# A change to a kernel

A Trainium2 kernel in Tile. Each change is traced through the code before it is run; then its result is given, and at the end why.

## The inputs

From the reference program:

~~~python
D_MODEL = 2048
BATCH = 1
SEQ = 256
DEPTH = 1
N_MEM = 256
RET_HEADS = 8
RET_QK_DIM = 128
RET_V_DIM = 256
D_RET_QK = RET_HEADS * RET_QK_DIM
D_RET_V = RET_HEADS * RET_V_DIM
RET_CHUNK = 128
RNN_WIDTH = D_MODEL
RNN_BLOCKS = 16
RNN_BLOCK = RNN_WIDTH // RNN_BLOCKS
RNN_CONV = 4
RG_C = 8.0
XA_HEADS = 4
XA_HEAD_DIM = D_MODEL // XA_HEADS
D_FF = 5632
FFN_CONV = 3
ROPE_BASE = 10000.0
NORM_EPS = 1e-6
GN_EPS = 1e-5
MAX_POS_OFFSET = 1024
kernel_name = "hybrid_retention_rglru_gated_merge"
~~~

The reference program's inputs, by name, type and shape:

~~~text
x: float32 [1, 256, 2048]
mem: float32 [1, 256, 2048]
positions: int32 [1, 256]
norm_mix_w: float32 [1, 2048]
w_in: float32 [1, 2048, 14336]
ret_gn_w: float32 [1, 2048]
rnn_conv_w: float32 [1, 4, 2048]
rnn_conv_b: float32 [1, 2048]
rg_w_a: float32 [1, 16, 128, 128]
rg_b_a: float32 [1, 2048]
rg_w_x: float32 [1, 16, 128, 128]
rg_b_x: float32 [1, 2048]
rg_lambda: float32 [1, 2048]
w_proj_ret: float32 [1, 2048, 2048]
w_proj_rnn: float32 [1, 2048, 2048]
w_mix_out: float32 [1, 2048, 2048]
norm_xa_w: float32 [1, 2048]
norm_mem_w: float32 [1, 2048]
xa_w_q: float32 [1, 2048, 2048]
xa_w_k: float32 [1, 2048, 2048]
xa_w_v: float32 [1, 2048, 2048]
xa_w_o: float32 [1, 2048, 2048]
norm_ffn_w: float32 [1, 2048]
ffn_w_up: float32 [1, 2048, 11264]
ffn_conv_w: float32 [1, 3, 11264]
ffn_conv_b: float32 [1, 11264]
ffn_w_down: float32 [1, 5632, 2048]
final_norm_w: float32 [2048]
~~~

## The kernel

This version passes the check below. Parts that the changes do not touch are left out, as marked.

~~~python
from contextlib import ExitStack, nullcontext
import numpy as np
import concourse.bass as bass
import concourse.tile as tile
from concourse import mybir
from concourse._compat import with_exitstack
F32 = mybir.dt.float32
F32R = mybir.dt.float32r
I32 = mybir.dt.int32
U16 = mybir.dt.uint16
AF = mybir.ActivationFunctionType
ALU = mybir.AluOpType
AX = mybir.AxisListType
P = 128
D = 2048
S = 256
NT = D // P
HEADS = 8
DK = 128
DV = 256
XH = 4
XD = D // XH
FF = 5632
NF = FF // P
BW = 512
KC = 4
KH = 2
RAW_BUFS = 3
PART_BUFS = 6
AHEAD = 2
WARM = 7
FREE = 300
RG_WAIT = 3
EPS = 1e-6
GN_EPS = 1e-5
FF_PARTS = [4, 4, 3]
EARLY = [2, 2, 4, 4, 4]
O_Q, O_K, O_V, O_G = 0, 1024, 2048, 4096
O_XR, O_YR, O_GA, O_GB = 6144, 8192, 10240, 12288
C_INVF, C_SIGN, C_DEC = 0, 1, 2
C_WIDTH = C_DEC + HEADS * S
def constants():
    c = np.zeros((P, C_WIDTH), np.float32)
    half = DK // 2
    inv = np.float32(10000.0) ** (
        -np.arange(half, dtype=np.float32) * np.float32(2.0) / np.float32(DK)
    )
    c[:, C_INVF] = np.concatenate([inv, inv])
    c[:, C_SIGN] = np.where(np.arange(P) < half, 1.0, -1.0)
    rel = np.arange(S, dtype=np.float64)[None, :] - np.arange(P, dtype=np.float64)[:, None]
    for h in range(HEADS):
        lg = np.log1p(-(2.0 ** (-5.0 - h)))
        dec = np.where(rel >= 0, np.exp(lg * np.maximum(rel, 0.0)), 0.0) * DK**-0.5
        c[:, C_DEC + h * S : C_DEC + (h + 1) * S] = dec
    return c
def weight_plan():
    plan = []
    for g in range(2):
        for c in (O_Q, O_K):
            plan += [("w_in", 0, NT, c + g * BW), ("w_in", 0, NT, O_V + g * 1024 + (c == O_K) * BW)]
        plan += [("w_in", 0, NT, O_G + g * 1024 + b * BW) for b in range(2)]
    for b in range(4):
        plan += [("w_in", 0, NT, c + b * BW) for c in (O_XR, O_YR)]
    gates = [("w_in", 0, NT, O_GB + b * BW) for b in range(4)]
    sums = [("w_proj_rnn", 0, NT, b * BW) for b in range(4)]
    plan += [gates[0]] + [one for b in range(3) for one in (gates[b + 1], sums[b])] + [sums[3]]
    for b in range(4):
        plan += [("w_in", 0, NT, O_GA + b * BW), ("w_proj_ret", 0, NT, b * BW)]
    plan += [("w_mix_out", 0, NT, b * BW) for b in range(4)]
    plan += [(w, 0, NT, b * BW) for b in range(4) for w in ("xa_w_k", "xa_w_q")]
    plan += [(w, 0, NT, b * BW) for w in ("xa_w_v", "xa_w_o") for b in range(4)]
    for kind, *a in ff_plan():
        if kind == "down":
            plan += [("ffn_w_down", a[0] * BW, 4 * a[1], b * BW) for b in range(4)]
        else:
            plan.append(("ffn_w_up", 0, NT, (0 if kind == "gate" else FF) + a[0] * BW))
    return plan
def gate_up_at():
    return [w for w, *_ in weight_plan()].index("ffn_w_up")
def ff_plan():
    out, b0 = [], 0
    for nb_ in FF_PARTS:
        ups = [(kind, b) for b in range(b0, b0 + nb_) for kind in ("gate", "value")]
        if b0:
            ups[1:1] = [("down",) + before]
        out += ups
        before = (b0, nb_)
        b0 += nb_
    return out + [("down",) + before]
def pieces(i, nk):
    sizes = EARLY if i < 2 else [KC] * (nk // KC)
    return [(sum(sizes[:j]), n) for j, n in enumerate(sizes)]
def in_turn(products):
    return [c for o in products for c in o[:-1]] + [o[-1] for o in products]
def weight_stream():
    out = [
        [(w, row + k * P, n, c) for k, n in pieces(i, nk)]
        for i, (w, row, nk, c) in enumerate(weight_plan())
    ]
    out[:2] = [[one for pair in zip(*out[:2]) for one in pair]]
    out[-4:-1] = [in_turn(out[-4:-1])]
    for w in ("w_mix_out", "xa_w_o"):
        i = [c[0][0] for c in out].index(w)
        out[i : i + 2] = [in_turn(out[i : i + 2])]
    return [one for chunks in out for one in chunks]
def chunk(inputs, name, row, n, c):
    w = np.asarray(inputs[name])[0][row : row + n * P, c : c + BW].reshape(n, P, BW)
    return w.transpose(1, 0, 2)
def weights_in_order(inputs):
    out = [chunk(inputs, *one).reshape(-1) for one in weight_stream()[1:]]
    return np.concatenate(out)
@with_exitstack
def hybrid_layer(
    ctx: ExitStack,
    tc: tile.TileContext,
    x: bass.AP,
# ... lines 117 to 127 left out
    out: bass.AP,
):
    nc = tc.nc
    act, dve, pe, pool, sp = nc.scalar, nc.vector, nc.tensor, nc.gpsimd, nc.sync
    cp = ctx.enter_context(tc.tile_pool(name="cp", bufs=1))
    wp = ctx.enter_context(tc.tile_pool(name="wp", bufs=2))
    bp = ctx.enter_context(tc.tile_pool(name="bp", bufs=27))
    tp = ctx.enter_context(tc.tile_pool(name="tp", bufs=10))
    sp_ = ctx.enter_context(tc.tile_pool(name="sp", bufs=2))
    pm = ctx.enter_context(tc.tile_pool(name="pm", bufs=3, space=bass.MemoryType.PSUM))
    px = ctx.enter_context(tc.tile_pool(name="px", bufs=2, space=bass.MemoryType.PSUM))
    count = [0]
    def nm(s):
        count[0] += 1
        return f"{s}_{count[0]}"
    def big(shape, dt=F32, s="b"):
        return bp.tile(shape, dt, tag="big", name=nm(s))
    def tmp(s="t"):
        return tp.tile([P, 2, S], F32, tag="tmp", name=nm(s))
    def acc():
        return pm.tile([P, 2, BW], F32, tag="acc", name=nm("acc"))
    def small(shape=(P, 2, S)):
        return px.tile(list(shape), F32, tag="sm", name=nm("sm"))
    def load_rows(src, c, cs=slice(0, BW), t=None):
        if t is None:
            t = big([P, 2, BW], s="nat")
        rows = src[0].rearrange("(t p) d -> p t d", p=P)
        sp.dma_start(out=t[:, :, cs], in_=rows[:, :, c * BW + cs.start : c * BW + cs.stop])
        return t
    def load(out, in_, pin):
        i = sp.dma_start(out=out, in_=in_)
        if pin:
            tc.keep_in_program_order(i)
    def load_half(src, i):
        t = big([P, 2 * BW], s="nat")
        load(t, src[0, i // 2 * P : (i // 2 + 1) * P, i % 2 * 2 * BW : (i % 2 + 1) * 2 * BW], src is x)
        return t
    NF2 = 2 * NF
    pa = cp.tile([P, P], F32, name="pa")
    pb = cp.tile([P, 80], F32, name="pb")
    pf = cp.tile([P, 4, NF2], F32, name="pf")
    cid = cp.tile([P, C_DEC], F32, name="cid")
    invf = cid[:, C_INVF : C_INVF + 1]
    sign = cid[:, C_SIGN : C_SIGN + 1]
    ones = cp.tile([P, P], F32, name="ones")
    dve.memset(ones, 1.0)
    mhalf = cp.tile([P, 8], F32, name="mhalf")
    dve.memset(mhalf, -0.5)
    early = sp_.tile([P, 1], F32, tag="pt3", bufs=2, name="early")
    act.activation(early, ones[:, 0:1], AF.Identity, scale=ones[:, 1:2])
    warm = px.tile([P, 2, S], F32, tag="sm", name="warm")
    for _ in range(WARM):
        pe.matmul(warm[:, 0, 0:P], ones, ones, start=True, stop=True)
    def mm(*a, **k):
        tc.keep_in_program_order(pe.matmul(*a, **k))
    plan = weight_plan()
    stream = weight_stream()
    ahead, taken, gemms = [], [0], [0]
    xin = []
    def load_x(n):
        while len(xin) < n:
            xin.append(load_half(x, len(xin)))
    at, scale0, split = [0], [], []
    landed = []
    def behind_of(t, by):
        tc.keep_in_program_order(pool.tensor_copy(t[:, 0, 0:1], by))
    behind = []
    in_order = {len(EARLY) * 2 + sum(a[2] // KC for a in plan[2 : gate_up_at() + 1]) + 1}
    def prefetch(n):
        while len(ahead) < n and taken[0] < len(stream):
            i = taken[0]
            name, row, nk, c = stream[i]
            taken[0] += 1
            if i == 0:
                both = wp.tile([P, KC, BW], F32, tag="raw", bufs=RAW_BUFS, name=nm("raw"))
                flat = both.rearrange("p k n -> p (k n)")[:, 0 : NT + KH * (S + BW)]
                cut = NT + S + BW
                for cs in (slice(0, cut), slice(cut, NT + KH * (S + BW))):
                    load(flat[:, cs], head[:, cs], True)
                both = flat[:, NT:].rearrange("p (k n) -> p k n", k=KH)
                scale0.append(flat[:, 0:NT])
                landed.append(flat[:, 0:1])
                raw = both[:, :, S:]
                xs.raw.append(both[:, :, 0:S])
            else:
                size = nk * P * BW
                src = wall[at[0] : at[0] + size].rearrange("(p k n) -> p k n", p=P, k=nk)
                at[0] += size
            if i == 0:
                pass
            elif i < 4:
                raw = big([P, KH, BW], s="raw")
                if i == 1:
                    landed.append(raw[:, 0, 0:1])
                elif i == 2:
                    behind_of(raw, landed[0])
                    tc.keep_in_program_order(pool.tensor_copy(pa[:, 0:NT], scale0[0]))
            else:
                raw = wp.tile([P, KC, BW], F32, tag="raw", bufs=RAW_BUFS, name=nm("raw"))
            k2 = row // (KH * P)
            early = i < 2 * len(EARLY)
            own = early and i % 2 == 0
            cuts = () if i == 0 else range(0, nk + 1, KH) if i < 6 else (0, nk)
            if own:
                xs.load(k2 + 1)
            for a, b in zip(cuts, cuts[1:]):
                with tc.issue_after(behind[-1]) if i in in_order else nullcontext():
                    load(raw[:, a:b, :], src[:, a:b, :], early)
                if own and a == 0:
                    xs.load(k2 + nk // KH)
            if i >= 6:
                load_x(min(4, 2 * i - 11))
            if i == 8:
                load(cid, consts[:, 0:C_DEC], True)
                load(pa[:, 16:P], by_feature[:, 16:P], True)
                load(pb, by_feature[:, P : P + 80], True)
            if i == 13:
                load(pf.rearrange("p a n -> p (a n)"), by_feature[:, P + 80 :], True)
            if i in (8, 9):
                for b in (2 * i - 16, 2 * i - 15):
                    sum_squares(xin[b], ss0, b)
            parts = []
            for k in range(0, nk, KH):
                if own:
                    xs[k2 + k // KH]
                hi = wp.tile([P, KH, BW], F32R, tag="hi", bufs=PART_BUFS, name=nm("hi"))
                lo = wp.tile([P, KH, BW], F32R, tag="lo", bufs=PART_BUFS, name=nm("lo"))
                for cs in (slice(k, k + 1), slice(k + 1, k + 2)) if i < 4 else (slice(k, k + KH),):
                    ds = slice(cs.start - k, cs.stop - k)
                    if i == 0 and cs.start == 0:
                        dve.tensor_copy(hi[:, ds], raw[:, cs, :])
                    else:
                        act.copy(hi[:, ds], raw[:, cs, :])
                    with tc.issue_after(split[cs.start]) if i == 0 else nullcontext():
                        dve.tensor_tensor(
                            out=lo[:, ds], in0=raw[:, cs, :], in1=hi[:, ds].bitcast(F32), op=ALU.subtract
                        )
                parts.append((hi, lo))
            ahead.append(((row, c), parts))
    pending, step = [], [0]
    def later(n, fn):
        pending.append((step[0] + n + 1, fn))
    def chunks(nk, w, row, c):
        i = gemms[0]
        assert plan[i] == (w, row, nk, c), (i, w, row, nk, c)
        gemms[0] += 1
        for k, n in pieces(i, nk):
            prefetch(1)
            (r_, c_), parts = ahead.pop(0)
            assert (r_, c_) == (row + k * P, c)
            prefetch(AHEAD)
            yield k, n, parts
            step[0] += 1
            due = [p for p in pending if p[0] <= step[0]]
            pending[:] = [p for p in pending if p[0] > step[0]]
            for _, fn in due:
                fn()
    def ended(steps):
        for a in steps:
            pass
        return a
    def products_n(o, sx, hi, lo, tt, start, stop):
        h = sx[:, tt * P : (tt + 1) * P]
        l = sx[:, S + tt * P : S + (tt + 1) * P]
        mm(o, h, hi, start=start, stop=False)
        mm(o, l, hi, start=False, stop=False)
        yield
        mm(o, h, lo, start=False, stop=stop)
        yield
    def steps_n(w, row, st, nk, col):
        a = acc()
        first = gemms[0] == 0
        for k0, n, parts in chunks(nk, w, row, col):
            def tile_(tt, kk):
                k = k0 + kk
                hi, lo = (t[:, kk % KH, :] for t in parts[kk // KH])
                return products_n(a[:, tt, :], st[k // 2][:, k % 2, :], hi, lo, tt, k == 0, k == nk - 1)
            if first and k0 == 0:
                for kk in range(n):
                    for _ in zip(*(tile_(tt, kk) for tt in range(2))):
                        pass
            else:
                for tt in range(2):
                    for kk in range(n):
                        for _ in tile_(tt, kk):
                            pass
                    if tt == 0 and isinstance(st, Pairs):
                        st[min(NT, k0 + 3 * n) // 2 - 1]
            yield a
    def gemm_n(*args):
        return ended(steps_n(*args))
    def product(o, l, r, start, stop):
        for i, (a, b) in enumerate(((l[0], r[0]), (l[0], r[1]), (l[1], r[0]))):
            mm(o, a, b, start=start and i == 0, stop=stop and i == 2, skip_group_check=True)
    def halves(t, j, cs=slice(0, S)):
        return t[:, j, cs], t[:, j, S + cs.start : S + cs.stop]
    def by_dma(rows, then, wait=1, pin=False):
        planes = big([P, 2, 2, BW], U16, s="pl")
        turned_ = big([P, 2, 4, S], U16, s="pt")
        words = rows.bitcast(U16).rearrange("p t (n h) -> p t h n", h=2)
        for tt in range(2):
            with tc.high_priority(FREE):
                act.copy(planes[:, tt], words[:, tt])
            turning = sp.dma_start_transpose(
                out=turned_.rearrange("p h f s -> p (h f) s")[:, :, tt * P : (tt + 1) * P],
                in_=planes[:, tt].rearrange("p h n -> p (h n)"),
            )
            if pin:
                behind.append(turning.ins)
        def join():
            f = big([P, 4, S], s="f")
            halves_ = f.bitcast(U16).rearrange("p f (s h) -> p h f s", h=2)
            for tt in range(2):
                cs = slice(tt * P, (tt + 1) * P)
                act.copy(halves_[:, :, :, cs], turned_[:, :, :, cs])
            then(f)
        later(wait, join)
    def turned_rows(a, r, then, wait=1, urgent=True):
        rows = big([P, 2, BW], s="rows")
        with tc.high_priority(FREE) if urgent else nullcontext():
            for tt in range(2):
                if r is None:
                    dve.tensor_copy(rows[:, tt, :], a[:, tt, :])
                else:
                    dve.tensor_scalar_mul(rows[:, tt, :], a[:, tt, :], r[:, tt : tt + 1])
        by_dma(rows, then, wait)
    def split_pair(src, scale=None):
        t = big([P, 2, BW], F32R, s="s")
        if scale is None:
            act.copy(t[:, :, 0:S], src)
            dve.tensor_tensor(out=t[:, :, S:BW], in0=src, in1=t[:, :, 0:S].bitcast(F32), op=ALU.subtract)
        else:
            act.mul(t[:, :, 0:S], src, scale)
            dve.scalar_tensor_tensor(
                out=t[:, :, S:BW], in0=src, scalar=scale, in1=t[:, :, 0:S].bitcast(F32),
                op0=ALU.mult, op1=ALU.subtract,
            )
        return t
    def split_rows(a, r):
        hi, lo = (big([P, 2, BW], F32R, s="v") for _ in range(2))
        for tt in range(2):
            c = r[:, tt : tt + 1]
            act.mul(hi[:, tt, :], a[:, tt, :], c)
            dve.scalar_tensor_tensor(
                out=lo[:, tt, :], in0=a[:, tt, :], scalar=c, in1=hi[:, tt, :].bitcast(F32),
                op0=ALU.mult, op1=ALU.subtract,
            )
        return hi, lo
    def split_cols(src, wcol):
        t = big([P, 2, BW], F32R, s="s")
        for j in range(2):
            act.activation(t[:, j, 0:S], src[:, j, :], AF.Identity, scale=wcol(j))
            low = dve.scalar_tensor_tensor(
                out=t[:, j, S:BW], in0=src[:, j, :], scalar=wcol(j), in1=t[:, j, 0:S].bitcast(F32),
                op0=ALU.mult, op1=ALU.subtract,
            )
            if len(split) < KH:
                split.append(low.ins)
        return t
    half_rs0 = cp.tile([P, 2], F32, name="half_rs0")
    def col(t, base):
        return lambda i: t[:, base + i : base + i + 1]
    p_cb = col(pa, 80)
    def p_mix(i):
        return (scale0[0] if i < KH else pa)[:, i : i + 1]
    def p_cw(i, t):
        return pa[:, 16 + i * 16 + t : 17 + i * 16 + t]
    p_xa, p_mem, p_ffn = (col(pb, b) for b in (32, 48, 64))
    def sum_squares(rows, ss, i):
        tc.keep_in_program_order(act.activation(rows, rows, AF.Square, accum_out=ss[:, i // 2, i % 2 : i % 2 + 1]))
    def sums():
        return sp_.tile([P, 2, 4], F32, tag="ss0", name=nm("ss"))
    def rstd_rows(ss):
        var = sp_.tile([P, 2], F32, tag="var", name=nm("var"))
        dve.tensor_reduce(out=var, in_=ss, axis=AX.X, op=ALU.add)
        return rsqrt_small(var, 2, 1.0 / D, EPS)
    ss0 = sums()[:, :, 0:2]
    def rsqrt_small(ap, n, scale, eps):
        v = sp_.tile([P, n], F32, tag="rv", bufs=4, name=nm("rv"))
        dve.tensor_scalar(out=v, in0=ap, scalar1=scale, scalar2=eps, op0=ALU.mult, op1=ALU.add)
        o = sp_.tile([P, n], F32, tag="ro", bufs=5, name=nm("ro"))
        pool.tensor_tensor(out=o, in0=v, in1=mhalf[:, 0:n], op=ALU.pow)
        return o
    class Pairs(list):
        def __init__(self, src, wcol, more):
            self.src, self.wcol, self.more, self.raw = src, wcol, more, []
        def load(self, n):
            while len(self.raw) < n:
                k2 = len(self.raw)
                many = 1 if k2 < 2 else 2
                t = big([P, 2 * many, S], s="xt")
                src = self.src[:, 2 * k2 : 2 * (k2 + many), :]
                if self is xs and k2 == 2:
                    behind_of(t, landed[1])
                load(t, src, self is xs)
                self.raw += [t[:, 2 * i : 2 * i + 2, :] for i in range(many)]
        def __getitem__(self, i):
            while len(self) <= i:
                k2 = len(self)
                self.load(min(NT // 2, k2 + self.more))
                self.append(split_cols(self.raw[k2], lambda j: self.wcol(2 * k2 + j)))
            return list.__getitem__(self, i)
    xs = Pairs(x_t, p_mix, 1)
    q_steps = steps_n("w_in", 0, xs, NT, O_Q)
    v_steps = steps_n("w_in", 0, xs, NT, O_V)
    for _ in EARLY[1:]:
# ... lines 434 to 441 left out
    cos = cp.tile([P, S], F32, name="cos")
    sin = cp.tile([P, S], F32, name="sin")
    TWO_PI = 2.0 * np.pi
# ... lines 445 to 447 left out
    MAGIC = 12582912.0
# ... lines 449 to 464 left out
    def rotated(q):
        cb = cos[:, None, :].to_broadcast([P, 2, S])
        ta, tb = tmp("ta"), tmp("tb")
        dve.tensor_tensor(out=ta, in0=q, in1=cb, op=ALU.mult)
        for lo_, hi_ in ((0, 64), (64, 128)):
            dve.tensor_tensor(
                out=tb[lo_:hi_], in0=q[64 - lo_ : 128 - lo_],
                in1=sin[64 - lo_ : 128 - lo_, None, :].to_broadcast([64, 2, S]), op=ALU.mult,
            )
        dve.tensor_add(ta, ta, tb)
        return split_pair(ta)
    ret, words = [], []
    def split_head(h):
        f = words[h // 2][:, 2 * (h % 2) : 2 * (h % 2) + 2, :]
        ret.append(split_cols(f, lambda j: half_gn[:, 2 * h + j : 2 * h + j + 1]))
    def retain(g, qr, kr, vs, dec, gates):
        stats = sp_.tile([P, 8, 2], F32, tag="mv", name=nm("mv"))
        raws = []
        def scores(hh):
# ... lines 484 to 488 left out
            pr_ = tp.tile([P, 384], F32, tag="pret", bufs=2, name=nm("pret"))
            dve.tensor_tensor(out=pr_[:, 0:S], in0=sc[:, 0:S], in1=dec[:, hh, :], op=ALU.mult)
            dve.tensor_tensor(out=pr_[:, S:384], in0=sc[:, S:384], in1=dec[:, hh, 0:P], op=ALU.mult)
            phi, plo = (tp.tile([P, 384], F32R, tag="tmp", name=nm("ps")) for _ in range(2))
# ... lines 493 to 495 left out
        def values(hh, phi, plo):
# ... lines 497 to 503 left out
            bn = sp_.tile([P, 2, 6], F32, tag="bn", name=nm("bn"))
# ... lines 505 to 524 left out
            def two_heads(i):
                rows = big([P, 2, BW], s="rows")
                for hh in (2 * i, 2 * i + 1):
                    for tt in range(2):
                        c = (hh % 2) * DV
                        act.mul(rows[:, tt, c : c + DV], raws[hh][:, tt, :], rstd[:, hh, tt : tt + 1])
                by_dma(rows, words.append, 4)
# ... lines 532 to 539 left out
            def rotate_both(f, o=turned[b]):
                o.append(rotated(f[:, 0:2, :]))
                later(0, lambda: o.append(rotated(f[:, 2:4, :])))
# ... lines 543 to 552 left out
        gates = []
# ... lines 554 to 562 left out
    def sm16(s):
        return cp.tile([P, 16], F32, name=s)
# ... lines 565 to 585 left out
    rnn = []
    def parts_of(src, copy, minus):
        hi, lo = (big(list(src.shape), F32R, s="rp") for _ in range(2))
        copy(hi, src)
        minus.tensor_tensor(out=lo, in0=src, in1=hi.bitcast(F32), op=ALU.subtract)
        return hi, lo
    def recur(b, wparts, xparts, xr, pr, aa, tt_, ti):
        for j in (2 * pr, 2 * pr + 1):
# ... lines 594 to 600 left out
            tr = tp.tile([P, S], F32, tag="tr", bufs=2, name=nm("tr"))
# ... lines 602 to 623 left out
    for b in range(4):
        rgw = big([P, 2, 4, P], s="rgw")
        for i, src in enumerate((rg_w_a, rg_w_x)):
            sp.dma_start(out=rgw[:, i], in_=src[0, 4 * b : 4 * b + 4].rearrange("g i j -> i g j"))
        xr, wparts = {}, []
        later(2, lambda wparts=wparts, rgw=rgw: wparts.extend(parts_of(rgw, pool.tensor_copy, pool)))
        def conv_x(f, b=b, xr=xr, wparts=wparts):
            xr[0] = big([P, 4, S], s="xr")
            for j in range(4):
# ... lines 633 to 635 left out
                for s in range(1, 4):
                    dve.scalar_tensor_tensor(
                        out=y[:, s:S], in0=z[:, 0 : S - s], scalar=p_cw(3 - s, t), in1=y[:, s:S],
                        op0=ALU.mult, op1=ALU.add,
                    )
            three, xparts = [], parts_of(xr[0], act.copy, dve)
            def both(pr):
                if pr == 0:
                    three.extend(big([P, 4, S], s=n) for n in ("aa", "tt", "ti"))
                recur(b, wparts, xparts, xr[0], pr, *three)
            for pr in range(2):
                later(RG_WAIT + pr, lambda pr=pr: both(pr))
        def gelu_y(f, xr=xr):
            for pr in range(2):
                y = f[:, 2 * pr : 2 * pr + 2, :]
                y2, th = tmp("y2"), tmp("yt")
                act.activation(y2, y, AF.Square)
                dve.tensor_scalar(out=y2, in0=y2, scalar1=0.044715 * K0, scalar2=K0, op0=ALU.mult, op1=ALU.add)
                dve.tensor_tensor(out=y2, in0=y2, in1=y, op=ALU.mult)
                act.activation(th, y2, AF.Tanh)
                dve.scalar_tensor_tensor(out=y, in0=th, scalar=1.0, in1=y, op0=ALU.add, op1=ALU.mult)
            for pr in range(2):
                o = tmp("rn")
                cs = slice(2 * pr, 2 * pr + 2)
                dve.tensor_tensor(out=o, in0=xr[0][:, cs, :], in1=f[:, cs, :], op=ALU.mult)
                rnn.append(split_pair(o, 0.5))
        turned_rows(gemm_n("w_in", 0, xs, NT, O_XR + b * BW), rs0, conv_x)
        turned_rows(gemm_n("w_in", 0, xs, NT, O_YR + b * BW), rs0, gelu_y, 6)
    def gate(c0, b):
        a = gemm_n("w_in", 0, xs, NT, c0 + b * BW)
        t = tp.tile([P, 2, BW], F32, tag="sig", bufs=2, name=nm("sig"))
        for tt in range(2):
            act.activation(t[:, tt, :], a[:, tt, :], AF.Tanh, scale=half_rs0[:, tt : tt + 1])
        return t
    def gated(t, w, st, b, o):
        z = gemm_n(w, 0, st, NT, b * BW)
        dve.scalar_tensor_tensor(out=o, in0=t, scalar=1.0, in1=z, op0=ALU.add, op1=ALU.mult)
        return o
    merged = []
    def turn_merged(f):
        for pr in range(2):
            merged.append(split_pair(f[:, 2 * pr : 2 * pr + 2, :], 0.5))
    mb, t = [], gate(O_GB, 0)
    for b in range(4):
        t, t_b = gate(O_GB, b + 1) if b < 3 else None, t
        mb.append(gated(t_b, "w_proj_rnn", rnn, b, big([P, 2, BW], s="mb")))
    for h in range(HEADS):
        later(h // 2, lambda h=h: split_head(h))
    for b in range(4):
        m = gated(gate(O_GA, b), "w_proj_ret", ret, b, big([P, 2, BW], s="m"))
        dve.tensor_add(m, m, mb[b])
        by_dma(m, turn_merged, 1 if b < 3 else 3)
    hrow = [load_rows(x, c) for c in range(4)]
    mnat = [load_half(mem, i) for i in range(4)]
    ms = Pairs(mem_t, p_mem, 3)
    def residual(w, st, out, wcol, steps=None):
        ss = sums()
        products = [steps_n(w, 0, st, NT, b * BW) for b in range(4)]
        for b in range(4):
            if steps:
                steps(b)
            if b == 0:
                for one in products[:2]:
                    for _ in range(NT // KC - 1):
                        next(one)
            h = hrow[b]
            dve.tensor_add(h, h, ended(products[b]))
            by_dma(h, lambda f, b=b: turn(f, b, out, wcol), 1 + (b == 1), b == 3 and steps is None)
            if b < 2:
                later(2 + b, lambda h=h, b=b: squares(h, ss, b))
            else:
                squares(h, ss, b)
        return ss
    def turn(f, b, out, wcol):
        for pr in range(2):
            out.append(split_cols(f[:, 2 * pr : 2 * pr + 2, :], lambda j: wcol(4 * b + 2 * pr + j)))
    def squares(y, ss, i):
        for tt in range(2):
            square(y[:, tt, :], ss[:, tt, i : i + 1])
    def square(y, o):
        junk = tp.tile([P, BW], F32, tag="tmp", name=nm("junk"))
        act.activation(junk[:, 0 : y.shape[1]], y, AF.Square, accum_out=o)
    rsms = []
    def memory_steps(b):
        if b == 0:
            ss = sums()[:, :, 0:2]
            for c in range(4):
                later(c, lambda c=c: sum_squares(mnat[c], ss, c))
            later(4, lambda: rsms.append(rstd_rows(ss)))
        if b == 2:
            ms.load(2)
            for k2 in range(4):
                later(2 + k2, lambda k2=k2: ms[k2])
    h1s = []
    ss1 = residual("w_mix_out", merged, h1s, p_xa, memory_steps)
    lscale = sp_.tile([P, 2], F32, tag="ls", name="lscale")
    dve.tensor_scalar_mul(lscale, rstd_rows(ss1), float(XD**-0.5))
    pTs, probs = [], []
    def softmax(b, q, k):
        lg = small()
        for tt in range(2):
# ... lines 737 to 741 left out
        mx, nb, sm, rsm = (sp_.tile([P, 2], F32, tag=f"sx{i}", name=nm("sx")) for i in range(4))
# ... lines 743 to 747 left out
        for tt in range(2):
# ... lines 749 to 753 left out
        for tt in range(2):
# ... lines 755 to 757 left out
    def split_block(f):
        return [split_pair(f[:, 2 * pr : 2 * pr + 2, :]) for pr in range(2)]
    def key_query(b):
        ks = []
        turned_rows(gemm_n("xa_w_k", 0, ms, NT, b * BW), rsms[0], lambda f: ks.extend(split_block(f)))
        def query(f):
            qs = split_block(f)
            later(1, lambda: softmax(b, qs, ks))
        turned_rows(gemm_n("xa_w_q", 0, h1s, NT, b * BW), None, query)
# ... lines 767 to 769 left out
    def attend(b, v):
        phi, plo = (tp.tile([P, 2, S], F32R, tag="tmp", name=nm("ps")) for _ in range(2))
        act.copy(phi, pTs[b])
        dve.tensor_tensor(out=plo, in0=pTs[b], in1=phi.bitcast(F32), op=ALU.subtract)
        a = acc()
        for tt in range(2):
            cs = slice(tt * P, (tt + 1) * P)
            for kt in range(2):
                product(
                    a[:, tt, :], (phi[:, kt, cs], plo[:, kt, cs]), [t[:, kt, :] for t in v], kt == 0, kt == 1
                )
        turned_rows(a, None, lambda f: osp.extend(split_block(f)))
    for b in range(XH):
        v = split_rows(gemm_n("xa_w_v", 0, ms, NT, b * BW), rsms[0])
        later(1, lambda b=b, v=v: attend(b, v))
# ... lines 785 to 787 left out
    def conv(z, t0, dst):
        for j in range(z.shape[1]):
            t = t0 + j
            y = dst[:, j, :]
            act.activation(y, z[:, j, :], AF.Identity, scale=pf[:, 2, t : t + 1], bias=pf[:, 3, t : t + 1])
            for s in range(1, 3):
                dve.scalar_tensor_tensor(
                    out=y[:, s:S], in0=z[:, j, 0 : S - s], scalar=pf[:, 2 - s, t : t + 1], in1=y[:, s:S],
                    op0=ALU.mult, op1=ALU.add,
                )
    def conv_up(c0, b, dst, then):
        def turned(f):
            conv(f, c0 // P + 4 * b, dst)
            then()
        turned_rows(gemm_n("ffn_w_up", 0, h2s, NT, c0 + b * BW), rs2, turned)
    def gate_up(gt, vl, hid):
        for pr in range(2):
            cs = slice(2 * pr, 2 * pr + 2)
            th, o = tmp("ft"), tmp("fo")
            act.activation(th, gt[:, cs, :], AF.Tanh, scale=0.5)
            dve.scalar_tensor_tensor(out=o, in0=th, scalar=1.0, in1=gt[:, cs, :], op0=ALU.add, op1=ALU.mult)
            dve.tensor_tensor(out=o, in0=o, in1=vl[:, cs, :], op=ALU.mult)
            hid.append(split_pair(o, 0.5))
    class Hidden:
        def __init__(self, hid, b0):
            self.hid, self.b0 = hid, b0
        def __getitem__(self, i):
            return self.hid[self.b0 + i // 2][i % 2]
    def down(b0, hid, n, final):
        steps = [steps_n("ffn_w_down", b0 * BW, hid, n, b * BW) for b in range(3 if final else 4)]
        if final:
            for st in steps:
                for _ in range(n // KC - 1):
                    next(st)
        for b, st in enumerate(steps):
            h = hrow[b]
            dve.tensor_add(h, h, ended(st))
            if final:
                finish(b)
        if final:
            last_down(b0, hid, n, 3)
    def last_down(b0, hid, n, b):
        h = hrow[b]
        half = sp_.tile([P, 1], F32, tag="half", bufs=1, name="half")
        dve.memset(half, 0.5)
        accs = [acc() for _ in range(3)]
        parts = [p for _, _, ps in chunks(n, "ffn_w_down", b0 * BW, b * BW) for p in ps]
        def total(o, tt, cs):
            for k in range(n):
                hi, lo = (t[:, k % KH, cs] for t in parts[k // KH])
                for _ in products_n(o, hid[k // 2][:, k % 2, :], hi, lo, tt, k == 0, k == n - 1):
                    pass
        for tt in range(2):
            last = big([P, BW + 1], s="last")
            before = sp_.tile([P, 1], F32, tag="pt3", bufs=2, name=nm("pt3"))
            if tt == 0:
                total(accs[0][:, 0, :], tt, slice(0, BW))
            for c in range(2):
                cs = slice(c * S, (c + 1) * S)
                o = accs[1 + c][:, 0, 0:S] if tt else accs[0][:, 0, cs]
                if tt:
                    total(o, tt, cs)
                y = last[:, c * S : (c + 1) * S + c]
                dve.tensor_add(last[:, cs], h[:, tt, cs], o)
                junk = tp.tile([P, S + 1], F32, tag="tr", bufs=2, name=nm("junk"))
                dve.scalar_tensor_tensor(
                    out=junk[:, 0 : S + c], in0=y, scalar=1.0 / D if c else 1.0, in1=y, op0=ALU.mult, op1=ALU.mult,
                    accum_out=ss3[:, tt, b + c : b + c + 1],
                )
                if c == 0:
                    dve.tensor_reduce(out=before, in_=ss3[:, tt, 0:4], axis=AX.X, op=ALU.add)
                    dve.tensor_scalar_add(before, before, EPS * D)
                    pool.tensor_tensor(out=last[:, BW : BW + 1], in0=before, in1=half, op=ALU.pow)
                    dve.tensor_tensor(out=last[:, cs], in0=last[:, cs], in1=wfin[1][:, 1, cs], op=ALU.mult)
            r = sp_.tile([P, 1], F32, tag="ro", bufs=5, name=nm("ro"))
            pool.tensor_tensor(out=r, in0=ss3[:, tt, 4:5], in1=mhalf[:, 0:1], op=ALU.pow)
            scaled = wp.tile([P, 4, BW], F32, tag="raw", bufs=RAW_BUFS, name=nm("out"))
            whole = scaled.rearrange("p c n -> p (c n)")
            for a in (0, S):
                dve.tensor_scalar_mul(scaled[:, 0, a : a + S], hrow[0][:, tt, a : a + S], r)
            act.mul(scaled[:, 1, :], hrow[1][:, tt, :], r)
            dve.tensor_scalar_mul(scaled[:, 2, :], hrow[2][:, tt, :], r)
            act.mul(scaled[:, 3, 0:S], last[:, 0:S], r)
            dve.scalar_tensor_tensor(
                out=scaled[:, 3, S:BW], in0=last[:, S:BW], scalar=r, in1=wfin[1][:, 1, S:BW],
                op0=ALU.mult, op1=ALU.mult,
            )
            for cs in (slice(0, S), slice(S, 2 * BW), slice(2 * BW, D)):
                sp.dma_start(out=out[0, tt * P : (tt + 1) * P, cs], in_=whole[:, cs])
    ss3 = sp_.tile([P, 2, 5], F32, tag="ss3", bufs=1, name="ss3")
    def finish(b):
        for tt in range(2):
            y = hrow[b][:, tt, :]
            square(y, ss3[:, tt, b : b + 1])
            dve.tensor_tensor(out=y, in0=y, in1=wfin[b // 2][:, b % 2, :], op=ALU.mult)
    hid, gts = {}, {}
    for kind, b, *n in ff_plan():
        if kind == "gate":
            gts[b] = big([P, 4, S], s="fg")
            conv_up(0, b, gts[b], lambda: None)
        elif kind == "value":
            vl = big([P, 4, S], s="fv")
            conv_up(FF, b, vl, lambda b=b, vl=vl: gate_up(gts[b], vl, hid.setdefault(b, [])))
        else:
            final = b + n[0] == NF // 4
            if final:
                wfin = []
                for i in range(2):
                    t = big([P, 2, BW], s="wf")
                    sp.dma_start(
                        out=t.rearrange("p a n -> p (a n)"),
                        in_=final_norm_w[i * 1024 : (i + 1) * 1024].partition_broadcast(P),
                    )
                    wfin.append(t)
            down(b, Hidden(hid, b), 4 * n[0], final)
_INS = ["x", "mem", "positions", "rg_w_a", "rg_w_x", "final_norm_w"]
_BY_FEATURE = [
    "norm_mix_w", "rnn_conv_w", "rnn_conv_b", "rg_b_a", "rg_b_x",
    "rg_lambda", "ret_gn_w", "norm_xa_w", "norm_mem_w", "norm_ffn_w", "ffn_conv_w", "ffn_conv_b",
]
def kernel(**inputs):
    import concourse.bacc as bacc
    from concourse.bass_utils import run_bass_kernel_spmd
    nc = bacc.Bacc("TRN2", target_bir_lowering=False, num_devices=1, dynamic_dma_scratch_size=1024)
    arrays, args = {}, []
    given = {name: np.ascontiguousarray(inputs[name]) for name in _INS}
    given["wall"] = weights_in_order(inputs)
    given["consts"] = constants()
    given["head"] = None
    for name in ("x", "mem"):
        by_feature = given[name][0].T.reshape(NT, P, S)
        given[name + "_t"] = np.ascontiguousarray(by_feature.transpose(1, 0, 2))
    first = chunk(inputs, *weight_stream()[0])
    first = np.concatenate([given["x_t"][:, 0:KH], first], axis=2).reshape(P, -1)
    scale = np.asarray(inputs["norm_mix_w"]).reshape(-1, P).T
    given["head"] = np.ascontiguousarray(np.concatenate([scale, first], axis=1))
    columns = [np.asarray(inputs[name]).reshape(-1, P).T for name in _BY_FEATURE]
    given["by_feature"] = np.ascontiguousarray(np.concatenate(columns, axis=1))
    for name, a in given.items():
        arrays[f"in_{name}"] = a
        args.append(
            nc.dram_tensor(f"in_{name}", a.shape, mybir.dt.from_np(a.dtype), kind="ExternalInput").ap()
        )
    args.append(nc.dram_tensor("out_0", (1, S, D), F32, kind="ExternalOutput").ap())
# ... lines 932 to 936 left out
~~~

## The check

Each version is built for the chip and then run in the instruction-level simulator with its race detector on. The run must end, and the outputs must be finite and agree with the reference within bounds. A version can fail by a data race, a semaphore race, a deadlock, NaN or inf, wrong values, a read of memory that it has not written, or a refusal by the build. The simulator fills memory that was never written with NaN and refuses most reads of bytes that still belong to an earlier tile. Tile gives a tile its slot at its first write; tiles of one tag take their slots in the order in which the code first writes them, while other ready work may be reordered; a deadlock over slots is found when the kernel is built.

## Change 1, to the kernel above

~~~diff
--- before.py
+++ after.py
@@ -35,6 +35,8 @@
 GN_EPS = 1e-5
 FF_PARTS = [4, 4, 3]
 EARLY = [2, 2, 4, 4, 4]
+SEVEN = (1, 3, 5)
+SEVEN_O = (3, 5)
 O_Q, O_K, O_V, O_G = 0, 1024, 2048, 4096
 O_XR, O_YR, O_GA, O_GB = 6144, 8192, 10240, 12288
 C_INVF, C_SIGN, C_DEC = 0, 1, 2
@@ -61,16 +63,16 @@
         plan += [("w_in", 0, NT, O_G + g * 1024 + b * BW) for b in range(2)]
     for b in range(4):
         plan += [("w_in", 0, NT, c + b * BW) for c in (O_XR, O_YR)]
-    gates = [("w_in", 0, NT, O_GB + b * BW) for b in range(4)]
-    sums = [("w_proj_rnn", 0, NT, b * BW) for b in range(4)]
-    plan += [gates[0]] + [one for b in range(3) for one in (gates[b + 1], sums[b])] + [sums[3]]
-    for b in range(4):
-        plan += [("w_in", 0, NT, O_GA + b * BW), ("w_proj_ret", 0, NT, b * BW)]
-    plan += [("w_mix_out", 0, NT, b * BW) for b in range(4)]
+    plan += [("w_in", 0, NT, O_GB + b * BW) for b in range(4)]
+    for w, c in (("w_proj_rnn", 0), ("w_in", O_GA), ("w_proj_ret", 0), ("w_mix_out", 0)):
+        plan += [(w, 0, NT, (c + b * BW, c + (b + 1) * BW, SEVEN)) for b in (0, 2)]
     plan += [(w, 0, NT, b * BW) for b in range(4) for w in ("xa_w_k", "xa_w_q")]
-    plan += [(w, 0, NT, b * BW) for w in ("xa_w_v", "xa_w_o") for b in range(4)]
+    plan += [("xa_w_v", 0, NT, b * BW) for b in range(4)]
+    plan += [("xa_w_o", 0, NT, (0, BW, SEVEN_O))] + [("xa_w_o", 0, NT, b * BW) for b in (2, 3)]
     for kind, *a in ff_plan():
-        if kind == "down":
+        if kind == "down" and sum(a) < NF // 4:
+            plan += [("ffn_w_down", a[0] * BW, 4 * a[1], (b * BW, (b + 1) * BW, SEVEN)) for b in (0, 2)]
+        elif kind == "down":
             plan += [("ffn_w_down", a[0] * BW, 4 * a[1], b * BW) for b in range(4)]
         else:
             plan.append(("ffn_w_up", 0, NT, (0 if kind == "gate" else FF) + a[0] * BW))
@@ -87,23 +89,24 @@
         before = (b0, nb_)
         b0 += nb_
     return out + [("down",) + before]
-def pieces(i, nk):
-    sizes = EARLY if i < 2 else [KC] * (nk // KC)
+def pieces(i, nk, c):
+    sizes = EARLY if i < 2 else [KH] * (nk // KH) if isinstance(c, tuple) else [KC] * (nk // KC)
     return [(sum(sizes[:j]), n) for j, n in enumerate(sizes)]
 def in_turn(products):
     return [c for o in products for c in o[:-1]] + [o[-1] for o in products]
 def weight_stream():
     out = [
-        [(w, row + k * P, n, c) for k, n in pieces(i, nk)]
+        [(w, row + k * P, n, (*c[:2], k // KH in c[2]) if isinstance(c, tuple) else c) for k, n in pieces(i, nk, c)]
         for i, (w, row, nk, c) in enumerate(weight_plan())
     ]
     out[:2] = [[one for pair in zip(*out[:2]) for one in pair]]
     out[-4:-1] = [in_turn(out[-4:-1])]
-    for w in ("w_mix_out", "xa_w_o"):
-        i = [c[0][0] for c in out].index(w)
-        out[i : i + 2] = [in_turn(out[i : i + 2])]
     return [one for chunks in out for one in chunks]
 def chunk(inputs, name, row, n, c):
+    if isinstance(c, tuple):
+        a, b = (chunk(inputs, name, row, n, one) for one in c[:2])
+        order = (b[:, 0], a[:, 0], b[:, 1], a[:, 1]) if c[2] else (a[:, 0], a[:, 1], b[:, 0], b[:, 1])
+        return np.stack(order, axis=1)
     w = np.asarray(inputs[name])[0][row : row + n * P, c : c + BW].reshape(n, P, BW)
     return w.transpose(1, 0, 2)
 def weights_in_order(inputs):
@@ -131,7 +134,7 @@
     act, dve, pe, pool, sp = nc.scalar, nc.vector, nc.tensor, nc.gpsimd, nc.sync
     cp = ctx.enter_context(tc.tile_pool(name="cp", bufs=1))
     wp = ctx.enter_context(tc.tile_pool(name="wp", bufs=2))
-    bp = ctx.enter_context(tc.tile_pool(name="bp", bufs=27))
+    bp = ctx.enter_context(tc.tile_pool(name="bp", bufs=29))
     tp = ctx.enter_context(tc.tile_pool(name="tp", bufs=10))
     sp_ = ctx.enter_context(tc.tile_pool(name="sp", bufs=2))
     pm = ctx.enter_context(tc.tile_pool(name="pm", bufs=3, space=bass.MemoryType.PSUM))
@@ -192,7 +195,7 @@
     def behind_of(t, by):
         tc.keep_in_program_order(pool.tensor_copy(t[:, 0, 0:1], by))
     behind = []
-    in_order = {len(EARLY) * 2 + sum(a[2] // KC for a in plan[2 : gate_up_at() + 1]) + 1}
+    in_order = {sum(len(pieces(i, a[2], a[3])) for i, a in enumerate(plan[: gate_up_at() + 1])) + 1}
     def prefetch(n):
         while len(ahead) < n and taken[0] < len(stream):
             i = taken[0]
@@ -210,6 +213,8 @@
                 raw = both[:, :, S:]
                 xs.raw.append(both[:, :, 0:S])
             else:
+                if isinstance(c, tuple):
+                    nk *= 2
                 size = nk * P * BW
                 src = wall[at[0] : at[0] + size].rearrange("(p k n) -> p k n", p=P, k=nk)
                 at[0] += size
@@ -246,6 +251,9 @@
             if i in (8, 9):
                 for b in (2 * i - 16, 2 * i - 15):
                     sum_squares(xin[b], ss0, b)
+            if isinstance(c, tuple) and c[2]:
+                ahead.append(((row, c), seven_parts(raw)))
+                continue
             parts = []
             for k in range(0, nk, KH):
                 if own:
@@ -264,6 +272,22 @@
                         )
                 parts.append((hi, lo))
             ahead.append(((row, c), parts))
+    def weight_parts(src):
+        n = src.shape[1]
+        hi = wp.tile([P, KH, BW], F32R, tag="hi", bufs=PART_BUFS, name=nm("hi"))
+        lo = wp.tile([P, KH, BW], F32R, tag="lo", bufs=PART_BUFS, name=nm("lo"))
+        act.copy(hi[:, 0:n], src)
+        dve.tensor_tensor(out=lo[:, 0:n], in0=src, in1=hi[:, 0:n].bitcast(F32), op=ALU.subtract)
+        return [(hi[:, i, :], lo[:, i, :]) for i in range(n)]
+    def seven_parts(raw):
+        b12, b11, b22, b21 = (raw[:, i, :] for i in range(4))
+        p1, p3 = weight_parts(raw[:, 1:3])
+        (p2,) = weight_parts(raw[:, 3:4])
+        for o, a, b in ((b11, b12, b11), (b12, b12, b22), (b22, b11, b22), (b21, b22, b21)):
+            dve.tensor_tensor(out=o, in0=a, in1=b, op=ALU.add)
+        q3, q1 = weight_parts(raw[:, 0:2])
+        q2, q4 = weight_parts(raw[:, 2:4])
+        return [p1, p3, p2, q1, q3, q2, q4]
     pending, step = [], [0]
     def later(n, fn):
         pending.append((step[0] + n + 1, fn))
@@ -271,10 +295,10 @@
         i = gemms[0]
         assert plan[i] == (w, row, nk, c), (i, w, row, nk, c)
         gemms[0] += 1
-        for k, n in pieces(i, nk):
+        for k, n in pieces(i, nk, c):
             prefetch(1)
             (r_, c_), parts = ahead.pop(0)
-            assert (r_, c_) == (row + k * P, c)
+            assert (r_, c_) == (row + k * P, (*c[:2], k // KH in c[2]) if isinstance(c, tuple) else c)
             prefetch(AHEAD)
             yield k, n, parts
             step[0] += 1
@@ -316,6 +340,81 @@
             yield a
     def gemm_n(*args):
         return ended(steps_n(*args))
+    token_sums = {}
+    def sums_of(t):
+        if id(t) not in token_sums:
+            g = big([P, 2, 2, P], s="g")
+            o = big([P, 2, 4, P], F32R, s="ts")
+            s = tmp("tq").rearrange("p a (b n) -> p (a b) n", b=2)
+            flat = g.rearrange("p j i n -> p j (i n)")
+            dve.tensor_tensor(
+                out=flat, in0=t[:, :, 0:S].bitcast(F32), in1=t[:, :, S:BW].bitcast(F32), op=ALU.add
+            )
+            (a11, a21), (a12, a22) = ([g[:, j, i, :] for i in range(2)] for j in range(2))
+            for d, a, b, op in (
+                (0, a21, a22, ALU.subtract), (2, a11, a21, ALU.subtract),
+                (1, s[:, 0, :], a11, ALU.subtract), (3, a12, s[:, 1, :], ALU.add),
+            ):
+                dve.tensor_tensor(out=s[:, d, :], in0=a, in1=b, op=op)
+            act.copy(o[:, 0], s)
+            dve.tensor_tensor(out=o[:, 1], in0=s, in1=o[:, 0].bitcast(F32), op=ALU.subtract)
+            token_sums[id(t)] = (t, o)
+        return token_sums[id(t)][1]
+    def steps_pair(w, row, st, nk, c1, c2, seven=SEVEN):
+        last = max(seven)
+        banks, begun = {}, set()
+        banks["p2"], banks["p4"] = (lambda a: (a[:, 0, :], a[:, 1, :]))(acc())
+        banks["x3"], banks["n"] = (small((P, BW)) for _ in range(2))
+        def rows_of(name, left, right, end):
+            o = banks[name]
+            for i, (a, b) in enumerate(((0, 0), (1, 0), (0, 1))):
+                mm(o, left[a], right[b], start=name not in begun, stop=end and i == 2, skip_group_check=True)
+                begun.add(name)
+        o1 = o2 = None
+        for k0, n, parts in chunks(nk, w, row, (c1, c2, seven)):
+            k2 = k0 // KH
+            for i in seven:
+                if k2 < i <= k2 + 2:
+                    sums_of(st[i])
+            t = st[k2]
+            own = [
+                [(t[:, j, i * P : (i + 1) * P], t[:, j, S + i * P : S + (i + 1) * P]) for j in range(2)]
+                for i in range(2)
+            ]
+            if k2 in seven:
+                if "p1" not in banks:
+                    for a, b in (("p1", "p6"), ("p7", "x5")):
+                        two = acc()
+                        banks[a], banks[b] = two[:, 0, :], two[:, 1, :]
+                ts = sums_of(t)
+                s1, s2, s3, s4 = ((ts[:, 0, i, :], ts[:, 1, i, :]) for i in range(4))
+                lefts = (own[0][0], s4, own[0][1], s1, s3, s2, own[1][1])
+                for name, l, r in zip(("p1", "x3", "p2", "x5", "p7", "p6", "p4"), lefts, parts):
+                    rows_of(name, l, r, k2 == last and name in ("p1", "x5", "p7", "p6"))
+                if k2 == last:
+                    o1, o2 = (big([P, 2, BW], s="o") for _ in range(2))
+                    with tc.high_priority(FREE):
+                        act.copy(o1[:, 0, :], banks["p1"])
+                        for o, a, b, op in (
+                            (o2[:, 0, :], o1[:, 0, :], banks["p6"], ALU.add),
+                            (o1[:, 1, :], o2[:, 0, :], banks["p7"], ALU.add),
+                            (o2[:, 1, :], banks["x5"], o1[:, 1, :], ALU.subtract),
+                            (o2[:, 0, :], banks["x5"], o2[:, 0, :], ALU.subtract),
+                        ):
+                            dve.tensor_tensor(out=o, in0=a, in1=b, op=op)
+            else:
+                end = k0 + n == nk
+                for b, names in enumerate((("p2", "p4"), ("x3", "n"))):
+                    hi, lo = parts[b]
+                    for tt, name in enumerate(names):
+                        for j in range(KH):
+                            rows_of(name, own[tt][j], (hi[:, j, :], lo[:, j, :]), end and j == KH - 1)
+            yield o1, o2
+        with tc.high_priority(FREE):
+            for o, a in ((o1[:, 0, :], "p2"), (o1[:, 1, :], "p4"), (o2[:, 0, :], "x3"), (o2[:, 1, :], "n")):
+                dve.tensor_tensor(out=o, in0=o, in1=banks[a], op=ALU.add)
+    def pair(*args):
+        return ended(steps_pair(*args))
     def product(o, l, r, start, stop):
         for i, (a, b) in enumerate(((l[0], r[0]), (l[0], r[1]), (l[1], r[0]))):
             mm(o, a, b, start=start and i == 0, stop=stop and i == 2, skip_group_check=True)
@@ -661,45 +760,48 @@
                 rnn.append(split_pair(o, 0.5))
         turned_rows(gemm_n("w_in", 0, xs, NT, O_XR + b * BW), rs0, conv_x)
         turned_rows(gemm_n("w_in", 0, xs, NT, O_YR + b * BW), rs0, gelu_y, 6)
-    def gate(c0, b):
-        a = gemm_n("w_in", 0, xs, NT, c0 + b * BW)
-        t = tp.tile([P, 2, BW], F32, tag="sig", bufs=2, name=nm("sig"))
+    def tanh_rows(t, a):
         for tt in range(2):
             act.activation(t[:, tt, :], a[:, tt, :], AF.Tanh, scale=half_rs0[:, tt : tt + 1])
         return t
-    def gated(t, w, st, b, o):
-        z = gemm_n(w, 0, st, NT, b * BW)
-        dve.scalar_tensor_tensor(out=o, in0=t, scalar=1.0, in1=z, op0=ALU.add, op1=ALU.mult)
-        return o
+    def gated(t, z):
+        dve.scalar_tensor_tensor(out=z, in0=t, scalar=1.0, in1=z, op0=ALU.add, op1=ALU.mult)
     merged = []
     def turn_merged(f):
         for pr in range(2):
             merged.append(split_pair(f[:, 2 * pr : 2 * pr + 2, :], 0.5))
-    mb, t = [], gate(O_GB, 0)
-    for b in range(4):
-        t, t_b = gate(O_GB, b + 1) if b < 3 else None, t
-        mb.append(gated(t_b, "w_proj_rnn", rnn, b, big([P, 2, BW], s="mb")))
+    ts = [tanh_rows(big([P, 2, BW], s="sig"), gemm_n("w_in", 0, xs, NT, O_GB + b * BW)) for b in range(4)]
+    mb = []
+    for b in (0, 2):
+        for i, z in enumerate(pair("w_proj_rnn", 0, rnn, NT, b * BW, (b + 1) * BW)):
+            gated(ts[b + i], z)
+            mb.append(z)
     for h in range(HEADS):
-        later(h // 2, lambda h=h: split_head(h))
-    for b in range(4):
-        m = gated(gate(O_GA, b), "w_proj_ret", ret, b, big([P, 2, BW], s="m"))
-        dve.tensor_add(m, m, mb[b])
-        by_dma(m, turn_merged, 1 if b < 3 else 3)
+        later(4 + h, lambda h=h: split_head(h))
+    ts = []
+    for b in (0, 2):
+        ts += [tanh_rows(a, a) for a in pair("w_in", 0, xs, NT, O_GA + b * BW, O_GA + (b + 1) * BW)]
+    for b in (0, 2):
+        for i, m in enumerate(pair("w_proj_ret", 0, ret, NT, b * BW, (b + 1) * BW)):
+            gated(ts[b + i], m)
+            dve.tensor_add(m, m, mb[b + i])
+            by_dma(m, turn_merged, 1 + (b + i == 3))
     hrow = [load_rows(x, c) for c in range(4)]
     mnat = [load_half(mem, i) for i in range(4)]
     ms = Pairs(mem_t, p_mem, 3)
     def residual(w, st, out, wcol, steps=None):
         ss = sums()
-        products = [steps_n(w, 0, st, NT, b * BW) for b in range(4)]
+        sources = []
         for b in range(4):
             if steps:
                 steps(b)
-            if b == 0:
-                for one in products[:2]:
-                    for _ in range(NT // KC - 1):
-                        next(one)
+            if not sources:
+                if b == 0 or steps:
+                    sources += pair(w, 0, st, NT, b * BW, (b + 1) * BW, *(() if steps else (SEVEN_O,)))
+                else:
+                    sources.append(gemm_n(w, 0, st, NT, b * BW))
             h = hrow[b]
-            dve.tensor_add(h, h, ended(products[b]))
+            dve.tensor_add(h, h, sources.pop(0))
             by_dma(h, lambda f, b=b: turn(f, b, out, wcol), 1 + (b == 1), b == 3 and steps is None)
             if b < 2:
                 later(2 + b, lambda h=h, b=b: squares(h, ss, b))
@@ -813,19 +915,20 @@
             self.hid, self.b0 = hid, b0
         def __getitem__(self, i):
             return self.hid[self.b0 + i // 2][i % 2]
-    def down(b0, hid, n, final):
-        steps = [steps_n("ffn_w_down", b0 * BW, hid, n, b * BW) for b in range(3 if final else 4)]
-        if final:
-            for st in steps:
-                for _ in range(n // KC - 1):
-                    next(st)
+    def down(b0, hid, n):
+        for b in (0, 2):
+            for i, z in enumerate(pair("ffn_w_down", b0 * BW, hid, n, b * BW, (b + 1) * BW)):
+                dve.tensor_add(hrow[b + i], hrow[b + i], z)
+    def down_final(b0, hid, n):
+        steps = [steps_n("ffn_w_down", b0 * BW, hid, n, b * BW) for b in range(3)]
+        for st in steps:
+            for _ in range(n // KC - 1):
+                next(st)
         for b, st in enumerate(steps):
             h = hrow[b]
             dve.tensor_add(h, h, ended(st))
-            if final:
-                finish(b)
-        if final:
-            last_down(b0, hid, n, 3)
+            finish(b)
+        last_down(b0, hid, n, 3)
     def last_down(b0, hid, n, b):
         h = hrow[b]
         half = sp_.tile([P, 1], F32, tag="half", bufs=1, name="half")
@@ -899,7 +1002,7 @@
                         in_=final_norm_w[i * 1024 : (i + 1) * 1024].partition_broadcast(P),
                     )
                     wfin.append(t)
-            down(b, Hidden(hid, b), 4 * n[0], final)
+            (down_final if final else down)(b, Hidden(hid, b), 4 * n[0])
 _INS = ["x", "mem", "positions", "rg_w_a", "rg_w_x", "final_norm_w"]
 _BY_FEATURE = [
     "norm_mix_w", "rnn_conv_w", "rnn_conv_b", "rg_b_a", "rg_b_x",
~~~

### Trace

1. Diff in order.
 - Constants `SEVEN`, `SEVEN_O`.
 - `weight_plan`: the `w_proj_rnn`, O_GA, `w_proj_ret`, `w_mix_out`, part of `xa_w_o` and non-final down entries become column pairs; the gate order changes.
 - `pieces`, `weight_stream`, `chunk`: paired layout in `wall`.
 - `bp` goes from 27 to 29 slots.
 - `in_order` is recounted; `prefetch` doubles `nk` and branches.
 - New `weight_parts`, `seven_parts` (tags hi, lo, raw).
 - New `sums_of` (tags big, tmp) and `steps_pair` (tags acc, sm, big).
 - The gate and merge stage, `residual`, `down`, `down_final` are rewritten; tag `sig` leaves the printed code.

2. Does the host layout match the device's view? For a paired entry, `pieces` gives `[KH] * 8` at nk 16, so 8 chunks. A seven chunk is stacked `(b[:, 0], a[:, 0], b[:, 1], a[:, 1])`, that is B12, B11, B22, B21, where rows are the two k tiles and columns are c1 and c2. The device unpacks `b12, b11, b22, b21`. A plain chunk is a0, a1, b0, b1; with `nk *= 2` it is 4, so parts[0] is c1 and parts[1] is c2, read as `parts[b]`. Size is 4·P·BW on both sides. Layout agrees.

3. Do the asserts hold? `pair("w_proj_rnn", 0, rnn, NT, 0, BW)` asks for c = (0, 512, (1,3,5)), the plan's tuple. `xa_w_o` passes SEVEN_O at b=0, then `gemm_n` at b=2,3, as planned. Down: parts (0,4) and (4,4) sum to 4 and 8, below 11, and go paired; (8,3) sums to 11 and stays plain for `down_final`. The stream's flag `k // KH in c[2]` equals the one in `chunks`. The last four entries are still the final down, so `in_turn(out[-4:-1])` is right.

4. Is the seven-product algebra right? `p1, p3, p2` are B11, B22, B21, split before overwriting. The in-place adds give T1=B11+B12, T3=B12+B22, T2=B11+B12+B22, T4=T2+B21. `q3, q1` are raw 0,1 = T3,T1; `q2, q4` are T2,T4. In `sums_of`: s1=A21-A22, s3=A11-A21, s2=s1-A11, s4=A12+s2.
 Products: p1=A11·B11, x3=s4·B22, p2=A12·B21, x5=s1·T1, p7=s3·T3, p6=s2·T2, p4=A22·T4.
 - C11 = p1+p2: right.
 - C21 = p1+p6+p7+p4: A11 gives B11-T2+T3=0, A21 gives T2-T3=B11, A22 gives T4-T2=B21. Right.
 - C12 = x5-p1-p6+x3: A21 gives T1-T2+B22=0, A22 cancels, A11 gives -B11+T2-B22=B12, A12 gives B22. Right.
 - C22 = x5-(p1+p6+p7)+n: A21 gives T1-T2+T3=B12, A22 gives T2-T1=B22, A11 gives 0. Right.
 Plain chunks add A1·c1 to p2, A2·c1 to p4, A1·c2 to x3, A2·c2 to n, landing in the same four outputs.

5. PSUM. Three `acc` tiles of two banks plus two `sm` banks make eight; a pair uses all. Each named bank is one full 2 KiB bank. `start=name not in begun` fires once per bank; the Trainium skill's PSUM page says first_mm clears only its own bank's bits. At k2=0 p2, p4, x3, n begin; p1, p6, p7, x5 begin at the first seven. Stops fall at k2==last for four and at k2==7 for the others. Each combining DVE op has one PSUM input: `o1 + p6`, `o2 + p7`, `x5 - o1`, `x5 - o2`, matching the PSUM page's limit of one.

6. Can another user of acc or sm block a pair? In `xa_w_o`, with step s at its start, attend(3) was queued `later(1)`, due s+2, after k2=1. It takes the second acc while only p2/p4 is open. SEVEN_O delays the other two to k2=3, and attend's acc is freed by `turned_rows`' row copies, which depend on earlier matmuls only. osp[4..5] come at s, osp[6..7] at s+4, before k2=4; `sums_of(st[5])` at k2=3 finds its entry. Printed softmax work ends within the 16 `xa_w_v` steps. No cycle appears.

7. Are other list operands present on time? merged: the m tiles 2 and 3 join at s+2 and s+3; k2=3 asks for st[5], appended before k2=2; st[6], st[7] before k2=3. ret: heads are due at steps 5 to 12 of O_GA's 16. rnn: O_YR's last wait of 6 expires at s+7, inside the 16 gate steps. `squares` for xa_w_o b=0,1 are due at s+3, s+4, inside the b=2 product. Hidden: the last value block joins during the next gate's four steps. All exist.

8. hi/lo have 6 slots; a seven chunk takes 4, a plain one 2. With a seven current, a plain and a seven ahead, 10 are named. The later four wait for release by the current chunk's matmuls, which need only earlier tiles; current 4 plus next 2 is 6, or 2 plus 4. Two sevens are never adjacent (1,3,5 in 0..7). Raw holds three; its in-place adds wait for p copies. No wait points forward.

9. big slots, 29. First rnn pair: xs 8, words 4, rnn 8, gate tiles 4, sums 3, o1/o2 2 = 29. The third `g` peaks at 24+2+2=28 before that. Second pair: gates 2,3, mb 2, o 2, sums 3, 20 others = 29. An exact fit, and the recur(3) temporaries are last used at s+3, before the first gate tile. O_GA: xs 8, mb 4, sums 3, ret 8, outputs 4 = 27. mix_out's second pair at k2=5: merged 8, hrow 4, sums 3, h1s 4, ms 3, mem raw 2, o 2 = 26. Down: h2s 8, hrow 4, hid 8, sums 3, o 2, gate tile 1 = 26, plus transients for one transpose, all completed by earlier code. Nothing beyond 29 is found in printed lines.

10. Space: bp grows 2·4096 = 8192 B; `sig` was 2·4096 = 8192 B. They cancel if the left-out part of `retain` does not use `sig`; those lines are not shown and not guessed at. Other new tiles reuse existing tags at no larger size: `o` [P,2,4,P] is 4096 B, `g` 2048 B.

11. Unwritten reads: when n=1, `hi[:, 0:1]` alone is written and read. `s` is written in all four rows 0,2,1,3 before `act.copy(o[:, 0], s)`, and row 1 before row 3. `token_sums` keeps t, so an id cannot be reused. `gated` and `tanh_rows(a, a)` run on identical addresses. `gate` was defined after the retention stage, so its removal leaves no earlier caller. `behind[-1]` is appended at xa_w_o b=3, ahead of the `ffn_w_up` chunk that `in_order` selects.

12. Weighing: algebra, layout, order and banks all close. The riskiest new access is the o1/o2 allocation in the first rnn pair, at exactly 29 slots, closed by `bufs=29` and by the products ending before `if k2 == last`. Residual doubt is space or a tile in unseen lines. The forecast is a pass.

Verdict before the run: it passes the check (chance of passing: 80 in 100).

### Result

The version passed the check. It also gave the right result on a Trainium2 chip.

## Why change 1 passed

A near version deadlocked:

~~~text
DeadlockException: Deadlock detected!
Tile acc_1806_9764 (needed by I-9765, InstMatmult from kernel.py::184) is waiting for a slot of tag 'acc' of pool 'pm' (bufs=3); all of that tag's slots are held by acc_1779_9658, acc_1802_9737, acc_1803_9738.
Tile hi_1811_9788 (needed by I-9790, InstTensorCopy from kernel.py::267) is waiting for a slot of tag 'hi' of pool 'wp' (bufs=6); all of that tag's slots are held by hi_1783_9663, hi_1785_9667, hi_1791_9707, hi_1793_9711, hi_1795_9719, hi_1797_9723.
[cut]
~~~

From that version to this one (the hunks that bear on the fault; 4 others are left out):

~~~diff
--- before.py
+++ after.py
@@ -37,4 +37,5 @@
 EARLY = [2, 2, 4, 4, 4]
 SEVEN = (1, 3, 5)
+SEVEN_O = (3, 5)
 O_Q, O_K, O_V, O_G = 0, 1024, 2048, 4096
 O_XR, O_YR, O_GA, O_GB = 6144, 8192, 10240, 12288
@@ -65,11 +66,11 @@
     plan += [("w_in", 0, NT, O_GB + b * BW) for b in range(4)]
     for w, c in (("w_proj_rnn", 0), ("w_in", O_GA), ("w_proj_ret", 0), ("w_mix_out", 0)):
-        plan += [(w, 0, NT, (c + b * BW, c + (b + 1) * BW)) for b in (0, 2)]
+        plan += [(w, 0, NT, (c + b * BW, c + (b + 1) * BW, SEVEN)) for b in (0, 2)]
     plan += [(w, 0, NT, b * BW) for b in range(4) for w in ("xa_w_k", "xa_w_q")]
     plan += [("xa_w_v", 0, NT, b * BW) for b in range(4)]
-    plan += [("xa_w_o", 0, NT, (0, BW))] + [("xa_w_o", 0, NT, b * BW) for b in (2, 3)]
+    plan += [("xa_w_o", 0, NT, (0, BW, SEVEN_O))] + [("xa_w_o", 0, NT, b * BW) for b in (2, 3)]
     for kind, *a in ff_plan():
         if kind == "down" and sum(a) < NF // 4:
-            plan += [("ffn_w_down", a[0] * BW, 4 * a[1], (b * BW, (b + 1) * BW)) for b in (0, 2)]
+            plan += [("ffn_w_down", a[0] * BW, 4 * a[1], (b * BW, (b + 1) * BW, SEVEN)) for b in (0, 2)]
         elif kind == "down":
             plan += [("ffn_w_down", a[0] * BW, 4 * a[1], b * BW) for b in range(4)]
@@ -360,6 +361,6 @@
             token_sums[id(t)] = (t, o)
         return token_sums[id(t)][1]
-    def steps_pair(w, row, st, nk, c1, c2):
-        last = max(i for i in SEVEN if i < nk // KH)
+    def steps_pair(w, row, st, nk, c1, c2, seven=SEVEN):
+        last = max(seven)
         banks, begun = {}, set()
         banks["p2"], banks["p4"] = (lambda a: (a[:, 0, :], a[:, 1, :]))(acc())
@@ -371,8 +372,8 @@
                 begun.add(name)
         o1 = o2 = None
-        for k0, n, parts in chunks(nk, w, row, (c1, c2)):
+        for k0, n, parts in chunks(nk, w, row, (c1, c2, seven)):
             k2 = k0 // KH
-            for i in SEVEN:
-                if k2 < i <= k2 + 2 and i < nk // KH:
+            for i in seven:
+                if k2 < i <= k2 + 2:
                     sums_of(st[i])
             t = st[k2]
@@ -381,5 +382,5 @@
                 for i in range(2)
             ]
-            if k2 in SEVEN:
+            if k2 in seven:
                 if "p1" not in banks:
                     for a, b in (("p1", "p6"), ("p7", "x5")):
@@ -797,5 +798,5 @@
             if not sources:
                 if b == 0 or steps:
-                    sources += pair(w, 0, st, NT, b * BW, (b + 1) * BW)
+                    sources += pair(w, 0, st, NT, b * BW, (b + 1) * BW, *(() if steps else (SEVEN_O,)))
                 else:
                     sources.append(gemm_n(w, 0, st, NT, b * BW))
~~~

The easiest place to break is the `xa_w_o` pair. `later(1, lambda b=b, v=v: attend(b, v))` for the last head falls due after the pair's k2=1 chunk, and `attend` then takes an `acc` of its own.

With `SEVEN`, the k2=1 chunk has already run `if "p1" not in banks:` and taken two more `acc` tiles, so the pair holds all three. The fourth belongs to `attend`. The pair's tiles are freed only after its later products. `mm` keeps matmuls in program order, so those products stand behind `attend`'s, which waits for one of these tiles; the k2=7 products also need the `osp` entries that this `attend` produces through `turned_rows`. That is a cycle.

The near version's message fits: `acc_1806_9764`, needed by a matmul, waits while `acc_1779_9658` and the adjacent `acc_1802_9737`, `acc_1803_9738` hold the tag. Likely these are p2/p4 and the two opened at the first seven; the message does not name the product. The blocked `hi` tile looks like a follow-on.

`SEVEN_O = (3, 5)`, passed by `*(() if steps else (SEVEN_O,))`, moves that opening to k2=3. When `attend` asks, one pair tile is held, so a slot can come free. The rule, same-tag tiles sharing `bufs=3` slots, comes from the code and the message.

The trace in hindsight. The forecast was right. Step 6 decided it: it placed `attend` after k2=1 with "only p2/p4" open and credited SEVEN_O, which is the near version's deadlock and its cure. Step 12 then named a different place, the 29 big slots, as riskiest.

Step 8 counts rightly: `seven_parts` calls `weight_parts` four times, so per tag a seven chunk takes 4 tiles and a plain one 2, and a current seven with a plain and a seven ahead names 4+2+4 = 10.

The pass shows that the space weighed in step 10 suffices, whatever the left-out lines use.

To carry over. When a product is changed to hold several tiles of one tag, check every deferred callback that falls due inside it: whether it takes the same tag, and whether the product's later matmuls stand behind it in program order or need its results.
